# A change to a kernel

A Trainium2 kernel in raw Bass. Each change is traced through the code before it is run; then its result is given, and at the end why.

## The inputs

From the reference program:

~~~python
D_MODEL = 1024
BATCH = 1
SEQ = 512
DEPTH = 2
GRID_W = 64
CTX_LEN = 256
HEAD_DIM = 64
MIX_W = D_MODEL
POOL_W = MIX_W // 4
POOL_WINDOWS = (2, 4, 8, 16)
POOL_GW = POOL_W // len(POOL_WINDOWS)
ATT_W = MIX_W // 2
ATT_HEADS = ATT_W // HEAD_DIM
ATT_KV_HEADS = max(1, ATT_HEADS // 4)
ATT_GROUP = ATT_HEADS // ATT_KV_HEADS
ATT_KV_W = ATT_KV_HEADS * HEAD_DIM
WINDOW = 128
ATT_BLOCK = 128
HG_VW = MIX_W - POOL_W - ATT_W
HG_HEADS = HG_VW // HEAD_DIM
HG_DK = HEAD_DIM
HG_DV = HEAD_DIM
HG_KW = HG_HEADS * HG_DK
HG_CHUNK = 64
IN_SIZES = (POOL_W, ATT_W, ATT_KV_W, ATT_KV_W, HG_KW, HG_KW, HG_KW, HG_VW, HG_VW)
IN_W = sum(IN_SIZES)
D_FF = 4 * D_MODEL
ROPE_BASE = 10000.0
EPS = 1e-6
NEG_BIG = -1e30
kernel_name = "hybrid_pool_swa_hgrn2_prefix_dit"
_drawn_inputs = setup_inputs
def setup_inputs(seed: int = 0) -> dict:
    key = jax.random.key(seed)
    ks = jax.random.split(key, 20)
    nrm = lambda k, shape, s: jax.random.normal(k, shape, jnp.float32) * s
    return {
        'x': nrm(ks[0], (BATCH, SEQ, D_MODEL), 1.0),
        'c': nrm(ks[1], (BATCH, D_MODEL), 1.0),
        'ctx': nrm(ks[2], (BATCH, CTX_LEN, D_MODEL), 1.0),
        'c_ctx': nrm(ks[3], (D_MODEL,), 1.0),
        'w_ada': nrm(ks[4], (DEPTH, D_MODEL, 6 * D_MODEL), D_MODEL ** -0.5),
        'b_ada': nrm(ks[5], (DEPTH, 6 * D_MODEL), 0.02),
        'norm1_w': 1.0 + nrm(ks[6], (DEPTH, D_MODEL), 0.1),
        'w_in': nrm(ks[7], (DEPTH, D_MODEL, IN_W), D_MODEL ** -0.5),
        'pool_w': nrm(ks[8], (DEPTH, len(POOL_WINDOWS), POOL_GW, POOL_GW), POOL_GW ** -0.5),
        'pool_scale': 1.0 + nrm(ks[9], (DEPTH, POOL_W), 0.1),
        'attn_sink': nrm(ks[10], (DEPTH, ATT_HEADS), 0.5),
        'hg_lower': nrm(ks[11], (DEPTH, 2, HG_KW), 0.5),
        'hg_norm_w': 1.0 + nrm(ks[12], (DEPTH, HG_DV), 0.1),
        'w_out': nrm(ks[13], (DEPTH, MIX_W, D_MODEL), MIX_W ** -0.5),
        'norm2_w': 1.0 + nrm(ks[14], (DEPTH, D_MODEL), 0.1),
        'w_mlp1': nrm(ks[15], (DEPTH, D_MODEL, D_FF), D_MODEL ** -0.5),
        'w_mlp2': nrm(ks[16], (DEPTH, D_FF, D_MODEL), D_FF ** -0.5),
        'final_norm_w': 1.0 + nrm(ks[17], (D_MODEL,), 0.1),
    }
def setup_inputs(seed=0):
    import zlib
    import numpy as np
    out = dict(_drawn_inputs(seed))
    spreads = {}
    factors = {'attn_sink': 8.0, 'hg_lower': 8.0}
    for name, (base, spread) in spreads.items():
        noise = np.random.default_rng([zlib.crc32(name.encode()), seed]).standard_normal(out[name].shape)
        drawn = base * np.exp(spread * noise) if base else spread * noise
        out[name] = __import__('jax').numpy.asarray(drawn.astype(out[name].dtype))
    for name, factor in factors.items():
        out[name] = (out[name] * factor).astype(out[name].dtype)
    return out
~~~

## The kernel

This version passes the check below. Parts that the changes do not touch are left out, as marked.

~~~python
from contextlib import ExitStack
import numpy as np
import concourse.bass as bass
from concourse import mybir
F32, F16, BF16, U8 = mybir.dt.float32, mybir.dt.float16, mybir.dt.bfloat16, mybir.dt.uint8
ALU = mybir.AluOpType
ACT = mybir.ActivationFunctionType
AX_X = mybir.AxisListType.X
P = 128
D = 1024
KC = D // P
LAT, CTX = 512, 256
TOK = LAT + CTX
NB = TOK // P
LB = LAT // P
DEPTH = 2
HD = 64
# ... lines 18 to 26 left out
UNSCALE = 1.0 / (W_SCALE * A_SCALE)
UNSCALE2 = 1.0 / (W_SCALE * H_SCALE)
RING = 4
AHEAD = 2
UNIT = KC * P
N_IN, N_OUT, N_UP, N_DOWN = 18, KC, FU, KC * (FF // D)
ADA_BLOCKS = 6 * D // 512
IN_ORDER = [("pool", 0), ("pool", 1), ("ff", 0), ("ff", 1), ("fb", 0), ("fb", 1), ("qh", 0), ("qh", 1),
            ("ih", 0), ("ih", 1), ("k", 0), ("va", 0), ("q", 0), ("q", 1), ("q", 2), ("q", 3), ("gh", 0), ("gh", 1)]
# ... lines 36 to 41 stand in the diff
    def weight():
        nonlocal w
        if w < DEPTH * (N_IN + N_OUT + N_UP + N_DOWN):
# ... lines 45 to 51 left out
    for _ in range(AHEAD):
# ... lines 53 to 58 left out
        for _ in range(N_OUT):
            weight()
        for _ in range(N_UP):
# ... lines 62 to 87 left out
SEG = ((8, 0, LAT), (8 + LAT + 8, LAT, CTX))
# ... lines 89 to 112 left out
    for n, (_, turned) in enumerate(steps):
# ... lines 114 to 118 left out
def build_program(nc, stream, xin, small_in, masks_in, out):
    stack = ExitStack()
    with stack:
# ... lines 122 to 126 left out
        act_hi = sb("act_hi", [P, KC, TOK], F16)
        act_lo = sb("act_lo", [P, KC, TOK], F16)
        arena = sb("arena", [P, FU * TOK + 64])
        stage = sb("stage", [P, RING, UNIT])
        w_hi = sb("w_hi", [P, RING, UNIT], F16)
        w_lo = sb("w_lo", [P, RING, UNIT], F16)
# ... lines 133 to 138 left out
        rst = sb("rst", [P, TOK])
# ... lines 140 to 151 left out
        dec = sb("dec", [P, 2, NB])
# ... lines 153 to 155 left out
        ident, ones, pair_ones = sm("ident"), sm("ones"), sm("pair_ones")
        hid = arena[:, 0:FU * TOK].bitcast(F16).rearrange("p (h u t) -> p h u t", h=2, u=FU)
        h32 = arena[:, 0:KC * TOK].rearrange("p (k t) -> p k t", k=KC)
# ... lines 159 to 172 left out
        qs = take(2 * TOK).rearrange("p (c t) -> p c t", c=2)
        kk = take(4 * TOK).rearrange("p (d c t) -> p d c t", d=2, c=2)
        cum_f = take(2 * TOK).rearrange("p (c b t) -> p c b t", c=2, b=NB)
        cum_b = take(2 * NB * 129).rearrange("p (c b t) -> p c b t", c=2, b=NB)
# ... lines 177 to 188 left out
        levels = []
# ... lines 190 to 192 left out
        kd = arena[:, 0:2 * TOK].rearrange("p (d t) -> p d t", d=2)
# ... lines 194 to 198 left out
        qi = take(2 * TOK).rearrange("p (d t) -> p d t", d=2)
# ... lines 200 to 202 left out
        sq = relu
        sq_sum = hid32[:, 1, :]
        ps = stack.enter_context(nc.psum_tensor("ps", [P, 8 * 512], F32))
        def bank(b, n=512, at=0):
            return ps[:, b * 512 + at:b * 512 + at + n]
        stage_full = [sem(f"stage_full{i}") for i in range(RING)]
        stage_taken = [sem(f"stage_taken{i}") for i in range(RING)]
        hi_ready = sem("hi_ready")
        unit_used = sem("unit_used")
# ... lines 212 to 215 left out
        sq_ready, sq_added, sq_used = sem("sq_ready"), sem("sq_added"), sem("sq_used")
        rst_log, rst_ready = sem("rst_log"), sem("rst_ready")
        h_scaled, h32_ready, hhi_ready, act_ready = sem("h_scaled"), sem("h32_ready"), sem("hhi_ready"), sem("act_ready")
# ... lines 219 to 225 stand in the diff
        S = [{n: sem(f"{n}_{l}") for n in names} for l in range(DEPTH)]
        block = stack.enter_context(nc.Block())
        def tokens(l):
            return TOK if l < DEPTH - 1 else LAT
        def parts(t):
            return [(0, LAT)] + ([(LAT, CTX)] if t == TOK else [])
# ... lines 232 to 254 left out
        def norm_tokens(idx):
            return LAT if idx == NORMS - 1 or idx == 2 * DEPTH - 1 else TOK
        @block.sync
        def _(sp):
# ... lines 259 to 265 left out
            for k in range(KC):
                sp.wait_ge(out_ready, k + 1)
                sp.dma_start(out[k * P:(k + 1) * P, :], h32[:, k, 0:LAT]).then_inc(out_sent, 16)
            sp.wait_ge(out_sent, 16 * KC)
        @block.scalar
        def _(act):
            act.dma_start(x[:, :, :], xin.rearrange("(k p) t -> p k t", p=P)).then_inc(x_here, 16)
            act.dma_start(masks32, masks_in).then_inc(masks_here, 16)
            def split_hi(w, i=0, per_w=0, per_n=0):
                n, more = place(W_AT, w, i, per_w, per_n)
                act.wait_ge(stage_full[n % RING], 16 * (n // RING + 1) + 16 * more * i)
                if w >= RING:
                    act.wait_ge(unit_used, w - RING + 1 + per_w * i)
                act.activation(w_hi[:, w % RING, :], stage[:, n % RING, :], ACT.Copy, scale=W_SCALE).then_inc(hi_ready, 1)
            def ada_copy(b, i=0, per_n=0):
                n, more = place(A_AT, 4 * b + 3, i, 4, per_n)
                act.wait_ge(stage_taken[n % RING], n // RING + 1 + more * i)
                if b > 0:
                    act.wait_ge(ada_cols, b + i)
                act.activation(ada_row[:, :], bank(6), ACT.Copy).then_inc(ada_copied, 1)
            act.wait_ge(small_here, 16)
            act.activation(sig_c[:, :, :], sm("c").rearrange("p (k v) -> p k v", v=2), ACT.Sigmoid).then_inc(setup_a, 1)
            act.wait_ge(setup_v, 1)
            act.activation(lwork[:, 0:2, :], lwork[:, 0:2, :], ACT.Exp).then_inc(setup_a, 1)
# ... lines 290 to 297 stand in the diff
            def inverse_rms(idx):
                act.wait_ge(sq_used, idx + 1)
                T = norm_tokens(idx)
                for n, (t0, t) in enumerate(parts(T)):
                    act.activation(rst[:, t0:t0 + t], bank(4 + n, t), ACT.Ln, bias=eps_t[:, 0:1], scale=1.0 / D).then_inc(rst_log, 1)
                    logs[0] += 1
                act.wait_ge(rst_log, logs[0])
                act.activation(rst[:, 0:T], rst[:, 0:T], ACT.Exp, scale=-0.5).then_inc(rst_ready, 1)
            def split_norm(idx):
                T = norm_tokens(idx)
                for k in range(KC):
                    act.wait_ge(h32_ready, idx * KC + k + 1)
# ... lines 310 to 318 stand in the diff
            for w in range(AHEAD):
                split_hi(w)
            for l in range(DEPTH):
                s = S[l]
                T = tokens(l)
                pp = parts(T)
# ... lines 325 to 327 left out
                for i, (name, c) in enumerate(IN_ORDER):
# ... lines 329 to 334 left out
                    if i == 0:
                        act.wait_ge(s["zeroed"], 1)
                    if name == "gh":
                        freed(act, G_IN[l] + IN_ORDER.index(("qh", c)))
                    act.wait_ge(unit_used, W_IN[l] + i + 1)
                    for n, (t0, t) in enumerate(pi):
# ... lines 341 to 356 left out
                        else:
                            ins = act.activation(qa[:, c, t0:t0 + t], src, ACT.Copy, scale=UNSCALE * HD ** -0.5)
                        ins.then_inc(tile_free[g % 2], inc)
                    if i == LOGS_AT:
                        act.wait_ge(s["k_ready"], 4)
                        for gi in range(4):
                            act.activation(gbuf[:, gi, :], gbuf[:, gi, :], ACT.Ln).then_inc(s["g_ready"], 1)
                for c in range(2):
                    act.wait_ge(s["pool_mm"], c + 1)
                    for n, (t0, t) in enumerate(pp):
# ... lines 367 to 372 stand in the diff
                freed(act, G_IN[l] + N_IN - 2)
                freed(act, G_IN[l] + N_IN - 1)
# ... lines 375 to 380 stand in the diff
                            act.wait_ge(s["pv_done"], pt - 1)
                        act.activation(prob_t[:, pt % 2, :], bank(4 + pt % 2), ACT.Copy).then_inc(s["pt_copied"], 1)
                        pt += 1
                    if scored:
                        qn, c = scored
                        n, j, keys, nl = quads[qn]
# ... lines 387 to 393 left out
                        act.activation(prob[:, qn % 2, c, 0:w_], ps[:, b0:b0 + w_], ACT.Exp,
                                       bias=st[:, 0, c:c + 1], accum_out=st[:, 2, c:c + 1]).then_inc(s["exped"], 1)
                        if c == 3:
                            act.wait_ge(s["esink_in"], qn + 1)
                            act.activation(st[:, 3, :], st[:, 1, :], ACT.Exp).then_inc(s["esink"], 1)
                    if step in outputs:
                        _, n, products = outputs[step]
# ... lines 401 to 425 stand in the diff
                def assemble(c):
                    act.wait_ge(s["diag_copied"], LEVELS * (c + 1))
                    for r in range(2):
                        rows = slice(HD * r, HD * r + HD)
                        act.activation(amat[c][rows, 0:nsp, :, rows].rearrange("p b h t -> p (b h) t"), diag[rows, c, 0:nsp].rearrange("p b h t -> p (b h) t"),
                                       ACT.Copy).then_inc(s["amat_ready"], 1)
                def squares_out(c):
# ... lines 433 to 435 left out
                    for n, (t0, t) in enumerate(pp):
                        act.activation(rst[:, t0:t0 + t], bank(6 + n, t), ACT.Square).then_inc(s["osq"], 1)
                def rms_out(c):
                    act.wait_ge(s["oss"], c + 1)
                    for n, (t0, t) in enumerate(pp):
                        act.activation(rst[:, t0:t0 + t], bank(4 + n, t), ACT.Ln, bias=eps_t[:, 0:1], scale=1.0 / HD).then_inc(s["orst_log"], 1)
                    act.wait_ge(s["orst_log"], (c + 1) * len(pp))
                    act.activation(rst[:, 0:T], rst[:, 0:T], ACT.Exp, scale=-0.5).then_inc(s["orst"], 1)
# ... lines 444 to 451 stand in the diff
                        exps += 1
                        act.wait_ge(s["d_ready"], 4 * exps)
                        for buf in levels[m % 2][0:2]:
                            act.activation(buf[:, 0:T], buf[:, 0:T], ACT.Exp).then_inc(s["e_ready"], 1)
                    if m > 0:
                        c, v = divmod(m - 1, LEVELS + 1)
                        if v < 2:
                            act.wait_ge(s["a_done"], m)
                            src = bank(2 * ((m - 1) % 2), nsp * P).rearrange("p (n t) -> p n t", t=HD)
# ... lines 461 to 465 left out
                        if v == 1:
                            act.activation(diag[:, c, 0:nsp].rearrange("p b h t -> p (b h) t"), src, ACT.Copy).then_inc(s["diag_copied"], 1)
# ... lines 468 to 539 left out
        def _(dve):
            links = [0]
            def link(ins):
                links[0] += 1
                ins.then_inc(dve_chain, 1)
                dve.wait_ge(dve_chain, links[0])
            def split_lo(w, i=0, per_w=0):
                n = W_AT[w] if isinstance(i, int) and per_w == 0 else place(W_AT, w, i, per_w, RING)[0]
                dve.wait_ge(hi_ready, w + 1 + per_w * i)
                dve.scalar_tensor_tensor(out=w_lo[:, w % RING, :], in0=stage[:, n % RING, :], scalar=W_SCALE,
                                         in1=w_hi[:, w % RING, :], op0=ALU.mult, op1=ALU.subtract).then_inc(stage_taken[n % RING], 1)
            def ada_mod(l, b, i=0):
                dve.wait_ge(ada_cols, ADA_BLOCKS * l + b + 1 + i)
                at = SMALL["b_ada"][0] + 48 * l + 4 * b + 4 * i
                dve.tensor_tensor(mod[l][:, bass.ds(4 * b + 4 * i, 4), :], bank(7, 8).rearrange("p (k v) -> p k v", v=2),
                                  small[:, bass.ds(at, 4)].unsqueeze(2).broadcast_to([P, 4, 2]), ALU.add).then_inc(mod_ready, 1)
# ... lines 556 to 566 left out
            dve.tensor_tensor(silu_c[:, :, 0:2], sm("c").rearrange("p (k v) -> p k v", v=2), sig_c[:, :, :], ALU.mult).then_inc(setup_done, 1)
            link(dve.tensor_tensor(lwork[:, 0, :], lwork[:, 0, :], lwork[:, 1, :], ALU.add))
            link(dve.reciprocal(lwork[:, 2, :], lwork[:, 0, :]))
            link(dve.tensor_tensor(lbt[:, 1, 0, :], lwork[:, 1, :], lwork[:, 2, :], ALU.mult))
            link(dve.tensor_scalar(lbt[:, 1, 1, :], lbt[:, 1, 0, :], -1.0, 1.0, ALU.mult, ALU.add))
            link(dve.tensor_scalar(nw64[:, :], small[:, SMALL["norm1"][0]:SMALL["norm1"][0] + 4 * KC], A_SCALE, None, ALU.mult))
            link(dve.tensor_scalar(hgw[:, :], sm("hg_norm"), A_SCALE * UNSCALE, None, ALU.mult))
            link(dve.tensor_scalar(neg_sink[:, :], sm("sink"), -1.0, None, ALU.mult))
            dve.tensor_scalar(psc[:, :], sm("pool_scale"), A_SCALE, None, ALU.mult).then_inc(setup_done, 1)
            dve.wait_ge(masks_here, 16)
# ... lines 577 to 586 stand in the diff
                for v in range(2):
                    link(dve.scalar_tensor_tensor(out=gains[:, 3 * half, :, v], in0=mod[l][:, o + 8:o + 16, v], scalar=1.0,
                                                  in1=nw64[:, 16 * half + 8 * l:16 * half + 8 * l + KC], op0=ALU.add, op1=ALU.mult))
                link(dve.tensor_scalar(gains[:, 3 * half + 1, :, :], mod[l][:, o:o + 8, :], A_SCALE, None, ALU.mult))
            def make_gate(l, half):
# ... lines 592 to 597 stand in the diff
                dve.wait_ge(rst_ready, idx + 1)
                if idx == NORMS - 1:
                    for k in range(KC):
                        dve.scalar_tensor_tensor(out=h32[:, k, 0:T], in0=x[:, k, 0:T], scalar=sm("final", k, 1), in1=rst[:, 0:T],
# ... lines 602 to 609 stand in the diff
                            ins = dve.tensor_scalar(h32[:, k - 1, t0:t0 + t], h32[:, k - 1, t0:t0 + t], gains[:, 3 * half, k - 1, n:n + 1],
                                                    gains[:, 3 * half + 1, k - 1, n:n + 1], ALU.mult, ALU.add)
                            if t0 + t == T:
                                ins.then_inc(h32_ready, 1)
# ... lines 614 to 624 stand in the diff
                    g = G_IN[l] + i
                    split_lo(W_IN[l] + i + AHEAD)
                    pi = parts(in_tokens(l, name))
                    if name in ("ff", "fb"):
                        gi = 2 * (name == "fb") + c
                        freed(dve, g)
                        dve.tensor_scalar(gbuf[:, gi, :], gbuf[:, gi, :], lbt[:, l, 1, gi:gi + 1], lbt[:, l, 0, gi:gi + 1],
                                          ALU.mult, ALU.add).then_inc(s["f_ready"], 1)
                        dve.wait_ge(s["f_ready"], gi + 1)
                        dve.tensor_scalar(kk[:, gi // 2, gi % 2, :], gbuf[:, gi, :], -1.0, 1.0, ALU.mult, ALU.add).then_inc(s["k_ready"], 1)
                    elif name in ("qh", "gh"):
                        for n, (t0, t) in enumerate(pi):
                            sigs += 1
                            dve.wait_ge(s["sig"], sigs)
                            dst, scale = (qs, UNSCALE) if name == "qh" else (gate, hgw[:, l:l + 1])
                            dve.scalar_tensor_tensor(out=dst[:, c, t0:t0 + t], in0=bank(g % 2 + 2 * n, t), scalar=scale, in1=sgt[:, c, t0:t0 + t],
                                                     op0=ALU.mult, op1=ALU.mult).then_inc(tile_free[g % 2], 2 // len(pi))
                    elif name in ("k", "q"):
# ... lines 643 to 647 left out
                        for r, jc in jobs:
# ... lines 649 to 653 left out
                            dve.tensor_tensor(v, rot[r, 0, :], rot[r, 1, :], ALU.add).then_inc(s["roped"], 1)
                            ropes += 1
                            dve.wait_ge(s["roped"], ropes)
# ... lines 657 to 659 left out
                    if 0 <= gi < 4:
                        dve.wait_ge(s["g_ready"], gi + 1)
                        for b in range(NB):
                            dst = cum_f[:, gi % 2, b, :] if gi < 2 else cum_b[:, gi % 2, b, 1:P + 1]
                            ins = dve.tensor_tensor_scan(dst, ones, gbuf[:, gi, b * P:(b + 1) * P], 0.0, ALU.mult, ALU.add)
                            if b < NB - 1:
                                links[0] += 1
                                ins.then_inc(dve_chain, 1)
                        ins.then_inc(s["cum_ready"], 1)
# ... lines 669 to 679 stand in the diff
                        link(dve.tensor_tensor(st[:, 4, :], st[:, 2, :], st[:, 3, :], ALU.add))
                        dve.reciprocal(st[:, 5, :], st[:, 4, :]).then_inc(s["rinv"], 1)
                    if scored:
                        qn, c = scored
                        n, j, keys, nl = quads[qn]
# ... lines 685 to 698 left out
                    if sums:
                        dve.wait_ge(s["rinv"], last + 1)
                        for c in (2, 3):
                            v = prob[:, last % 2, c, 0:P * len(quads[last][2])]
                            dve.tensor_scalar(v, v, stat[:, last % 2, 5, c:c + 1], A_SCALE, ALU.mult, ALU.mult).then_inc(s["normed_v"], 1)
                    if step in outputs:
                        low, n, _ = outputs[step]
# ... lines 706 to 719 stand in the diff
                        dve.wait_ge(s["s_done"], c)
                    done = c * 10 + ds[0] * 5
                    for m in range(1, NB):
                        for d in ds:
# ... lines 724 to 726 left out
                            for h in range(2):
                                r = slice(HD * h, HD * h + HD)
# ... lines 729 to 731 left out
                                else:
                                    ins = dve.scalar_tensor_tensor(out=state[r, d, cur, r], in0=state[r, d, prev, r], scalar=dec[r, d, prev:prev + 1],
                                                                   in1=src, op0=ALU.mult, op1=ALU.add)
                                ins.then_inc(s["st_ready" if h else "st_half"], 1)
                        done += len(ds)
                        dve.wait_ge(s["st_half"], done)
                        dve.wait_ge(s["st_ready"], done)
                def gate_out(c):
                    dve.wait_ge(s["osq"], (c + 1) * len(pp))
                    for n, (t0, t) in enumerate(pp):
                        dve.tensor_tensor(gate[:, c, t0:t0 + t], bank(6 + n, t), gate[:, c, t0:t0 + t], ALU.mult).then_inc(s["og"], 1)
                def scale_out(c):
                    dve.wait_ge(s["og"], (c + 1) * len(pp))
                    dve.wait_ge(s["orst"], c + 1)
                    dve.tensor_tensor(gate[:, c, 0:T], gate[:, c, 0:T], rst[:, 0:T], ALU.mult).then_inc(s["oy"], 1)
# ... lines 747 to 753 stand in the diff
                    if c < 2:
                        ek, eq, km, qm = levels[m % 2]
                        if m >= 2:
                            dve.wait_ge(s["a_done"], m - 1)
                        if v < LEVELS:
# ... lines 759 to 761 left out
                            for side in range(2):
                                o, e_, k_ = (b.rearrange("p (b s t) -> p b s t", s=2, t=h)[:, :, side] for b in (km[:, 0:T], ek[:, 0:T], kk[:, side, c, 0:T]))
                                dve.tensor_tensor(o, e_, k_, ALU.mult).then_inc(s["m_ready"], 1)
                            for hh in range(2):
                                r = slice(HD * hh, HD * hh + HD)
                                dve.tensor_tensor(qm[r, hh, 0:T], qs[r, c, 0:T], eq[r, 0:T], ALU.mult).then_inc(s["m_ready"], 1)
                        else:
                            dve.tensor_tensor(km[:, 0:T], kk[:, 0, c, 0:T], kk[:, 1, c, 0:T], ALU.add).then_inc(s["m_ready"], 2)
                            for hh in range(2):
                                r = slice(HD * hh, HD * hh + HD)
                                dve.tensor_copy(qm[r, hh, 0:T], qs[r, c, 0:T]).then_inc(s["m_ready"], 1)
# ... lines 773 to 817 left out
                def down(i, last=False):
                    for j in range(8):
                        if not (last and j >= 8 - AHEAD):
                            split_lo(W_DOWN[l] + j + AHEAD, i, 8)
                        if j % 4 == 3:
                            g = G_DOWN[l] + j // 4
                            dve.wait_ge(unit_used, W_DOWN[l] + j + 1 + 8 * i)
                            for n, (t0, t) in enumerate(pp):
                                xs = x[:, bass.ds(2 * i + j // 4, 1), t0:t0 + t]
                                dve.scalar_tensor_tensor(out=xs, in0=bank(g % 2 + 2 * n, t).unsqueeze(1),
                                                         scalar=gains[:, 5, bass.ds(2 * i + j // 4, 1), n], in1=xs,
                                                         op0=ALU.mult, op1=ALU.add).then_inc(tile_free[g % 2], 2 // len(pp))
# ... lines 830 to 842 left out
        def _(pool):
            links = [0]
            def link(ins):
                links[0] += 1
                ins.then_inc(pool_chain, 1)
                pool.wait_ge(pool_chain, links[0])
# ... lines 849 to 858 stand in the diff
                for k in range(KC):
                    pool.wait_ge(hhi_ready, KC * idx + k + 1)
                    pool.tensor_tensor(act_lo[:, k, 0:T], h32[:, k, 0:T], act_hi[:, k, 0:T], ALU.subtract).then_inc(act_ready, 1)
            pool.wait_ge(small_here, 16)
            for l in range(DEPTH):
                s = S[l]
                T = tokens(l)
                pp = parts(T)
# ... lines 867 to 869 left out
                pool.wait_ge(act_ready, KC * (2 * l + 1))
# ... lines 871 to 876 left out
                pool.memset(cum_b[:, 1, :, 0:1], 0.0).then_inc(s["zeroed"], 1)
                for c in range(2):
# ... lines 879 to 889 left out
                    for r, buf in ((slice(0, HD), a), (hi_rows, b)):
# ... lines 891 to 895 left out
                        ins = pool.tensor_tensor(pa[r, c, 8:PADW - 8], buf[r, 8:PADW - 8], pa[r, c, 8:PADW - 8], ALU.subtract)
                        if r.start == 0:
                            link(ins)
                        else:
                            ins.then_inc(s["pool_diff"], 1)
                            pool.wait_ge(s["pool_diff"], c + 1)
                for c in range(2):
                    pool.wait_ge(s["pool_hi"], c + 1)
                    pool.tensor_tensor(act_lo[:, c, 0:T], pa[:, c, 0:T], act_hi[:, c, 0:T], ALU.subtract).then_inc(s["pool_lo"], 1)
                pool.wait_ge(s["pool_lo"], 2)
                pool.memset(state[:, :, :, :], 0.0).then_inc(s["state_zero"], 1)
                quads = quads_of(l < DEPTH - 1)
                for qn, (n, j, keys, nl) in enumerate(quads):
                    pool.wait_ge(s["rinv"], qn + 1)
                    for c in (0, 1):
                        v = prob[:, qn % 2, c, 0:P * len(keys)]
# ... lines 912 to 920 stand in the diff
                        continue
                    h = P >> (v + 1)
                    if m >= 2:
                        pool.wait_ge(s["m_ready"], 4 * (m - 1))
                    ek, eq = (b[:, 0:T].rearrange("p (b n s t) -> p b n s t", b=nsp, s=2, t=h) for b in levels[m % 2][0:2])
                    f, g_ = (b[:, c, 0:nsp, 0:P].rearrange("p b (n s t) -> p b n s t", s=2, t=h) for b in (cum_f, cum_b))
                    shape = [P, nsp, P // (2 * h), h]
                    f_mid = f[:, :, :, 0, h - 1:h].broadcast_to(shape)
                    g_mid = g_[:, :, :, 1, 0:1].broadcast_to(shape)
# ... lines 930 to 935 stand in the diff
                def up(i):
                    for j in range(4):
                        u = 4 * i + j
# ... lines 939 to 946 left out
        def _(pe):
            def product(w, g, T, moving, k0, start, stop, i=0, per_w=0, per_n=0, per_g=0):
                n, more = place(W_AT, w, i, per_w, per_n)
                pe.wait_ge(stage_taken[n % RING], n // RING + 1 + more * i)
                if start and g >= 2:
                    pe.wait_ge(tile_free[g % 2], 2 * (g // 2) + per_g * i)
                hi, lo = moving
                for k in range(KC):
                    wh, wl = (b[:, w % RING, k * P:(k + 1) * P] for b in (w_hi, w_lo))
                    for which, (wt, m) in enumerate(((wh, hi), (wh, lo), (wl, hi))):
                        for b, (t0, t) in enumerate(parts(T)):
                            mm = pe.matmul(bank(g % 2 + 2 * b, t), wt, m[:, k0 + k, t0:t0 + t], start=(start and k == 0 and which == 0),
# ... lines 959 to 965 stand in the diff
                    pe.wait_ge(stage_taken[n % RING], n // RING + 1)
# ... lines 967 to 981 stand in the diff
                pe.wait_ge(tile_free[g % 2], 2 * (g // 2))
                for b in range(NB):
                    dst = bank(g % 2 + 2 * (b >= LB), P, P * (b % LB))
                    for k in range(KC):
                        wh, wl = (q[:, w % RING, k * P:(k + 1) * P] for q in (w_hi, w_lo))
                        ah, al = (q[:, k, b * P:(b + 1) * P] for q in (act_hi, act_lo))
                        for which, (st, mv) in enumerate(((ah, wh), (ah, wl), (al, wh))):
                            mm = pe.matmul(dst, st, mv, start=(k == 0 and which == 0), stop=(k == KC - 1 and which == 2), skip_group_check=True)
                mm.then_inc(unit_used, 1)
            def ada_unit(a, i=0, per_n=0, per_a=0):
                n, more = place(A_AT, a, i, per_a, per_n)
                pe.wait_ge(stage_full[n % RING], 16 * (n // RING + 1) + 16 * more * i)
# ... lines 994 to 996 left out
                for e in range(4):
                    mm = pe.matmul(bank(6, 256, 256 * q)[32 * e:32 * e + 32, :], silu_c[:, 4 * kh + e, :], stage[:, n % RING, 256 * e:256 * e + 256],
                                   start=(kh == 0), stop=(kh == 1), skip_group_check=True)
                mm.then_inc(stage_taken[n % RING], 1)
# ... lines 1001 to 1003 left out
            def ada_transpose(b, i=0):
                pe.wait_ge(ada_copied, b + 1 + i)
                if b > 0:
                    pe.wait_ge(mod_ready, b + i)
                for q in range(4):
                    mm = pe.matmul(bank(7, 2, 2 * q), ada_row[:, q * P:(q + 1) * P], sm("sel"), start=True, stop=True, skip_group_check=True)
# ... lines 1010 to 1018 stand in the diff
                mm = pe.matmul(bank(6 + n % 2)[HD * j:HD * j + HD, :], va[:, keys[ki], HD * j:HD * j + HD], prob_t[:, m % 2, :],
                               start=(ki == 0), stop=(ki == len(keys) - 1), skip_group_check=True)
                mm.then_inc(s["pv_done"], 1)
            act = (act_hi, act_lo)
# ... lines 1023 to 1029 left out
            for l in range(DEPTH):
# ... lines 1031 to 1053 left out
                for c in range(2):
                    pe.wait_ge(s["pool_diff"], c + 1)
                    for b, (t0, t) in enumerate(pp):
                        mm = pe.matmul(bank(2 * c + b, t), sm("pool_w", (2 * l + c) * P, P), pa[:, c, SEG[b][0]:SEG[b][0] + t], start=True, stop=True,
                                       skip_group_check=True)
                    mm.then_inc(s["pool_mm"], 1)
                quads = quads_of(l < DEPTH - 1)
# ... lines 1061 to 1066 left out
                for scored, turned in attention_steps(quads):
# ... lines 1068 to 1089 left out
                    for qn, ki in turned:
# ... lines 1091 to 1095 left out
                        for c in range(4):
                            mm = pe.transpose(bank(4 + pt % 2, P, P * c), prob[:, qn % 2, c, P * ki:P * ki + P], ident)
# ... lines 1098 to 1100 left out
                nsp = T // P
                pe.wait_ge(s["o_lo"], len(quads) // 2)
                def turn_keys(c, d):
# ... lines 1104 to 1106 left out
                    for b in range(NB):
                        mm = pe.transpose(bank(inter_bank(c, d), P, b * P), kd[:, d, b * P:b * P + P], ident)
                    mm.then_inc(s["kt_tr"], 1)
                def own_states(c, d):
                    pe.wait_ge(s["kt_copied"], 2 * c + d + 1)
                    for m in range(NB - 1):
                        b = (F_ORDER, B_ORDER)[d][m]
                        mm = pe.matmul(bank(own_bank(c, d), P, m * P), kt[:, d, b, :], hv[:, c, b, :], start=True, stop=True, skip_group_check=True)
                    mm.then_inc(s["p_done"], 1)
                def from_states(c):
# ... lines 1117 to 1123 left out
                    for b in range(nsp):
                        for d, order in enumerate((F_ORDER, B_ORDER)):
                            if b != order[0]:
                                mm = pe.matmul(bank(6 + (b >= LB), P, P * (b % LB)), state[:, d, b, :], qi[:, d, b * P:b * P + P],
                                               start=False, stop=False, skip_group_check=True)
                    mm.then_inc(s["s_done"], 1)
                def from_weights(c):
                    pe.wait_ge(s["amat_ready"], 2 * (c + 1))
                    pe.wait_ge(s["off_copied"], c + 1)
                    for b in range(nsp):
                        dst = bank(6 + (b >= LB), P, P * (b % LB))
                        for h in range(2):
                            r = slice(HD * h, HD * h + HD)
                            mm = pe.matmul(dst[r, :], hv[:, c, b, r], amat[c][:, b, h, :], start=False, stop=True, skip_group_check=True)
                    mm.then_inc(s["o_done"], 1)
                def head_squares(c):
                    pe.wait_ge(s["osq"], (c + 1) * len(pp))
                    pe.wait_ge(s["st_ready"], 20)
                    for b, (t0, t) in enumerate(pp):
                        mm = pe.matmul(bank(4 + b, t), pair_ones, rst[:, t0:t0 + t], start=True, stop=True, skip_group_check=True)
                    mm.then_inc(s["oss"], 1)
# ... lines 1145 to 1147 left out
                    own_states(0, d)
                for m in range(2 * (LEVELS + 1)):
                    v = m % (LEVELS + 1)
# ... lines 1151 to 1156 stand in the diff
                            k0, q0 = b * P + HD * half, b * P + HD * (1 - half if v == 0 else half)
                            mm = pe.matmul(bank(2 * (m % 2), P * nsp)[HD * half:HD * half + HD, b * P:b * P + P], km[:, k0:k0 + HD], qm[:, :, q0:q0 + HD],
                                           start=True, stop=True, skip_group_check=True)
                    mm.then_inc(s["a_done"], 1)
# ... lines 1161 to 1169 left out
                        own_states(1, 1)
                        from_weights(0)
                    if m == 12:
# ... lines 1173 to 1179 stand in the diff
                        taken(pe, s, 2 * (LEVELS + 1) - 1)
                    if k == 3:
                        head_squares(1)
                    if k == 6:
                        pe.wait_ge(s["oy_lo"], 1)
                    if k == 7:
                        pe.wait_ge(s["oy_lo"], 2)
                first_products(W_OUT[l], G_OUT[l], T, mixed)
# ... lines 1188 to 1218 left out
def _constants():
# ... lines 1220 to 1241 left out
    levels = np.zeros((P, 8, HD))
# ... lines 1243 to 1276 left out
        at, n = SMALL[name]
# ... lines 1278 to 1306 left out
~~~

## The check

Each version is built for the chip and then run in the instruction-level simulator with its race detector on. The run must end, and the outputs must be finite and agree with the reference within bounds. A version can fail by a data race, a semaphore race, a deadlock, NaN or inf, wrong values, a read of memory that it has not written, or a refusal by the build. The simulator fills memory that was never written with NaN and refuses most reads of bytes that still belong to an earlier tile.

## Change 1, to the kernel above

~~~diff
--- before.py
+++ after.py
@@ -36,6 +36,7 @@
 TOKEN_MAJOR = ("ih", "va")
 LOGS_AT = 8
 SUMS_AT = 9
+KEYS_STEP, QUERIES_STEP = -6, -2
 CTX_NEEDED_LAST = ("ff", "fb", "ih", "k", "va")
 def plan_stream():
     out, w, a = [], 0, 0
@@ -219,7 +220,7 @@
         hid32_ready, hidhi_ready, hid_ready = sem("hid32_ready"), sem("hidhi_ready"), sem("hid_ready")
         out_ready, out_sent = sem("out_ready"), sem("out_sent")
         dve_chain, pool_chain = sem("dve_chain"), sem("pool_chain")
-        names = ("zeroed pool_diff pool_mm pool_y pool_hi pool_lo state_zero sig f_ready k_ready g_ready roped cum_ready "
+        names = ("zeroed rows_zero pool_diff pool_mm pool_y pool_hi pool_lo state_zero sig f_ready k_ready g_ready roped cum_ready "
                  "scores negmax exped esink_in esink rinv normed normed_v pt_done pt_copied pv_done o_hi o_lo "
                  "e_inter w_inter kt_tr kt_copied p_done st_half st_ready s_done d_ready e_ready m_ready a_done off_half off_copied "
                  "diag_copied amat_ready o_done osq og oss orst_log orst oy oy_hi oy_lo").split()
@@ -290,8 +291,8 @@
             logs = [0]
             def square(idx, k, buf):
                 T = norm_tokens(idx)
-                if idx > 0 or k >= 2:
-                    act.wait_ge(sq_added, KC * idx - 1 + k)
+                if not isinstance(k, int) or k >= 2:
+                    act.wait_ge(sq_added, (KC - 1) * idx - 1 + k)
                 xs = x[:, k, 0:T] if isinstance(k, int) else x[:, bass.ds(k, 1), 0:T]
                 dst = sq[:, buf, 0:T] if isinstance(k, int) else sq[:, buf:buf + 1, 0:T]
                 act.activation(dst, xs, ACT.Square).then_inc(sq_ready, 1)
@@ -310,9 +311,9 @@
                     act.activation(act_hi[:, k, 0:T], h32[:, k, 0:T], ACT.Copy).then_inc(hhi_ready, 1)
             act.wait_ge(setup_done, 1)
             act.wait_ge(x_here, 16)
-            for k in range(KC):
-                square(0, k, k % 2)
             for b in range(4):
+                for k in range(3 * b, min(3 * b + 3, KC)):
+                    square(0, k, k % 2)
                 if b == 3:
                     inverse_rms(0)
                 ada_copy(b)
@@ -367,6 +368,25 @@
                         act.activation(pa[:, c, t0:t0 + t], bank(2 * c + n, t), ACT.Copy, scale=psc[:, 2 * l + c:2 * l + c + 1]).then_inc(s["pool_y"], 1)
                     act.wait_ge(s["pool_y"], (c + 1) * len(pp))
                     act.activation(act_hi[:, c, 0:T], pa[:, c, 0:T], ACT.Copy).then_inc(s["pool_hi"], 1)
+                nsp = T // P
+                def between_keys(c):
+                    if c == 0:
+                        act.wait_ge(s["state_zero"], 1)
+                    else:
+                        act.wait_ge(s["p_done"], 2 * c)
+                    for b in range(NB):
+                        act.activation(kd[:, 0, b * P:b * P + P], cum_f[:, c, b, :], ACT.Exp, bias=cum_f[:, c, b, P - 1:P], scale=-1.0).then_inc(s["e_inter"], 1)
+                    act.activation(kd[:, 1, :].rearrange("p (b t) -> p b t", b=NB), cum_b[:, c, :, 0:P], ACT.Exp).then_inc(s["e_inter"], 1)
+                def between_queries(c):
+                    if c > 0:
+                        act.wait_ge(s["s_done"], c)
+                    act.activation(qi[:, 0, 0:T].rearrange("p (b t) -> p b t", t=P), cum_f[:, c, 0:nsp, :], ACT.Exp).then_inc(s["e_inter"], 1)
+                    for b in range(nsp):
+                        act.activation(qi[:, 1, b * P:b * P + P], cum_b[:, c, b, 0:P], ACT.Exp, bias=cum_b[:, c, b, P:P + 1], scale=-1.0).then_inc(s["e_inter"], 1)
+                    if c > 0:
+                        act.wait_ge(s["st_ready"], 10)
+                    act.activation(dec[:, 0, :], cum_f[:, c, :, P - 1], ACT.Exp).then_inc(s["e_inter"], 1)
+                    act.activation(dec[:, 1, :], cum_b[:, c, :, P], ACT.Exp).then_inc(s["e_inter"], 1)
                 quads = quads_of(l < DEPTH - 1)
                 key_blocks = [len(q[2]) for q in quads]
                 act.wait_ge(s["cum_ready"], 4)
@@ -375,6 +395,10 @@
                 pt = 0
                 outputs = outputs_of(quads)
                 for step, (scored, turned) in enumerate(attention_steps(quads)):
+                    if step == KEYS_STEP + 4 * len(quads):
+                        between_keys(0)
+                    if step == QUERIES_STEP + 4 * len(quads):
+                        between_queries(0)
                     for _ in turned:
                         act.wait_ge(s["pt_done"], pt + 1)
                         if pt >= 2:
@@ -401,25 +425,6 @@
                         act.wait_ge(s["pv_done"], products)
                         act.activation(act_hi[:, 2:6, n * P:n * P + P], bank(6 + n % 2).rearrange("p (c t) -> p c t", c=4),
                                        ACT.Copy).then_inc(s["o_hi"], 1)
-                nsp = T // P
-                def between_keys(c):
-                    if c == 0:
-                        act.wait_ge(s["state_zero"], 1)
-                    else:
-                        act.wait_ge(s["p_done"], 2 * c)
-                    for b in range(NB):
-                        act.activation(kd[:, 0, b * P:b * P + P], cum_f[:, c, b, :], ACT.Exp, bias=cum_f[:, c, b, P - 1:P], scale=-1.0).then_inc(s["e_inter"], 1)
-                    act.activation(kd[:, 1, :].rearrange("p (b t) -> p b t", b=NB), cum_b[:, c, :, 0:P], ACT.Exp).then_inc(s["e_inter"], 1)
-                def between_queries(c):
-                    if c > 0:
-                        act.wait_ge(s["s_done"], c)
-                    act.activation(qi[:, 0, 0:T].rearrange("p (b t) -> p b t", t=P), cum_f[:, c, 0:nsp, :], ACT.Exp).then_inc(s["e_inter"], 1)
-                    for b in range(nsp):
-                        act.activation(qi[:, 1, b * P:b * P + P], cum_b[:, c, b, 0:P], ACT.Exp, bias=cum_b[:, c, b, P:P + 1], scale=-1.0).then_inc(s["e_inter"], 1)
-                    if c > 0:
-                        act.wait_ge(s["st_ready"], 10)
-                    act.activation(dec[:, 0, :], cum_f[:, c, :, P - 1], ACT.Exp).then_inc(s["e_inter"], 1)
-                    act.activation(dec[:, 1, :], cum_b[:, c, :, P], ACT.Exp).then_inc(s["e_inter"], 1)
                 def copy_keys(c, d):
                     act.wait_ge(s["kt_tr"], 2 * c + d + 1)
                     act.activation(kt[:, d].rearrange("p b k -> p (b k)"), bank(inter_bank(c, d), TOK), ACT.Copy).then_inc(s["kt_copied"], 1)
@@ -444,8 +449,6 @@
                 def split_out(c):
                     act.wait_ge(s["oy"], c + 1)
                     act.activation(act_hi[:, 6 + c, 0:T], gate[:, c, 0:T], ACT.Copy).then_inc(s["oy_hi"], 1)
-                between_keys(0)
-                between_queries(0)
                 exps = 0
                 for m in range(2 * (LEVELS + 1) + 1):
                     if m < 2 * (LEVELS + 1) and m % (LEVELS + 1) < LEVELS:
@@ -577,10 +580,6 @@
             dve.tensor_copy(masks[:, :, :], masks32[:, 0:4 * P].rearrange("p (v t) -> p v t", v=8)).then_inc(masks_ready, 1)
             dve.tensor_copy(band[:, :], masks32[:, 4 * P:7 * P]).then_inc(masks_ready, 1)
             dve.wait_ge(masks_ready, 2)
-            for b in range(4):
-                ada_mod(0, b)
-            for w in range(AHEAD):
-                split_lo(w)
             def make_gains(l, half):
                 o = 24 * half
                 dve.wait_ge(mod_ready, ADA_BLOCKS * (l + half) + (0 if half else 4))
@@ -592,6 +591,9 @@
                 o = 24 * half + 16
                 dve.wait_ge(mod_ready, ADA_BLOCKS * (l + 1))
                 link(dve.tensor_scalar(gains[:, 3 * half + 2, :, :], mod[l][:, o:o + 8, :], UNSCALE2 if half else UNSCALE, None, ALU.mult))
+            def over_rms(idx, k):
+                T = norm_tokens(idx)
+                dve.tensor_tensor(h32[:, k, 0:T], x[:, k, 0:T], rst[:, 0:T], ALU.mult).then_inc(h_scaled, 1)
             def norm(idx):
                 T = norm_tokens(idx)
                 half = idx % 2
@@ -602,8 +604,8 @@
                                                  op0=ALU.mult, op1=ALU.mult).then_inc(out_ready, 1)
                     return
                 for k in range(KC + 1):
-                    if k < KC:
-                        dve.tensor_tensor(h32[:, k, 0:T], x[:, k, 0:T], rst[:, 0:T], ALU.mult).then_inc(h_scaled, 1)
+                    if k < KC and idx > 0:
+                        over_rms(idx, k)
                     if k > 0:
                         dve.wait_ge(h_scaled, KC * idx + k)
                         for n, (t0, t) in enumerate(parts(T)):
@@ -614,11 +616,21 @@
                             else:
                                 links[0] += 1
                                 ins.then_inc(dve_chain, 1)
+            for b in range(3):
+                ada_mod(0, b)
+            dve.wait_ge(rst_ready, 1)
+            for k in range(KC):
+                over_rms(0, k)
+            ada_mod(0, 3)
+            make_gains(0, 0)
+            for w in range(AHEAD):
+                split_lo(w)
             for l in range(DEPTH):
                 s = S[l]
                 T = tokens(l)
                 pp = parts(T)
-                make_gains(l, 0)
+                if l > 0:
+                    make_gains(l, 0)
                 norm(2 * l)
                 sigs = ropes = 0
                 for i, (name, c) in enumerate(IN_ORDER):
@@ -669,11 +681,20 @@
                 make_gate(l, 0)
                 dve.wait_ge(dve_chain, links[0])
                 dve.wait_ge(s["cum_ready"], 4)
+                nsp = T // P
+                def between(c):
+                    dve.wait_ge(s["e_inter"], (c + 1) * (NB + nsp + 4))
+                    for d in range(2):
+                        dve.tensor_tensor(kd[:, d, :], kd[:, d, :], kk[:, d, c, :], ALU.mult).then_inc(s["w_inter"], 1)
+                    for d in range(2):
+                        dve.tensor_tensor(qi[:, d, 0:T], qi[:, d, 0:T], qs[:, c, 0:T], ALU.mult).then_inc(s["w_inter"], 1)
                 quads = quads_of(l < DEPTH - 1)
                 outputs = outputs_of(quads)
                 for step, (scored, turned) in enumerate(attention_steps(quads)):
                     last = step // 4 - 1
                     sums = step % 4 == 0 and 0 <= last < len(quads)
+                    if step == 4 * len(quads) + 2:
+                        between(0)
                     if sums:
                         st = stat[:, last % 2]
                         dve.wait_ge(s["esink"], last + 1)
@@ -706,14 +727,7 @@
                         dve.wait_ge(s["o_hi"], low + 1)
                         dve.tensor_tensor(act_lo[:, 2:6, n * P:n * P + P], bank(6 + n % 2).rearrange("p (c t) -> p c t", c=4),
                                           act_hi[:, 2:6, n * P:n * P + P], ALU.subtract).then_inc(s["o_lo"], 1)
-                nsp = T // P
                 dve.wait_ge(s["pv_done"], sum(len(q[2]) for q in quads))
-                def between(c):
-                    dve.wait_ge(s["e_inter"], (c + 1) * (NB + nsp + 4))
-                    for d in range(2):
-                        dve.tensor_tensor(kd[:, d, :], kd[:, d, :], kk[:, d, c, :], ALU.mult).then_inc(s["w_inter"], 1)
-                    for d in range(2):
-                        dve.tensor_tensor(qi[:, d, 0:T], qi[:, d, 0:T], qs[:, c, 0:T], ALU.mult).then_inc(s["w_inter"], 1)
                 def states(c, ds):
                     dve.wait_ge(s["p_done"], 2 * c + ds[-1] + 1)
                     if c > 0 and ds[0] == 0:
@@ -747,7 +761,6 @@
                 def split_out(c):
                     dve.wait_ge(s["oy_hi"], c + 1)
                     dve.tensor_tensor(act_lo[:, 6 + c, 0:T], gate[:, c, 0:T], act_hi[:, 6 + c, 0:T], ALU.subtract).then_inc(s["oy_lo"], 1)
-                between(0)
                 exps = 0
                 for m in range(2 * (LEVELS + 1) + 1):
                     c, v = divmod(m, LEVELS + 1)
@@ -849,10 +862,10 @@
             def add_squares(idx):
                 T = norm_tokens(idx)
                 link(pool.memset(sq_sum[:, 0:T], 0.0))
-                for k in range(KC):
+                for k in range(KC - 1):
                     pool.wait_ge(sq_ready, KC * idx + k + 1)
                     if k > 0:
-                        pool.wait_ge(sq_added, KC * idx + k)
+                        pool.wait_ge(sq_added, (KC - 1) * idx + k)
                     pool.tensor_tensor(sq_sum[:, 0:T], sq_sum[:, 0:T], sq[:, k % 2, 0:T], ALU.add).then_inc(sq_added, 1)
             def norm(idx):
                 T = norm_tokens(idx)
@@ -912,9 +925,6 @@
                         pool.tensor_scalar(v, v, stat[:, qn % 2, 5, c:c + 1], A_SCALE, ALU.mult, ALU.mult).then_inc(s["normed"], 1)
                 nsp = T // P
                 pool.wait_ge(s["pv_done"], sum(len(q[2]) for q in quads))
-                for _, _, _, q in levels:
-                    link(pool.memset(q[HD:P, 0, :], 0.0))
-                    link(pool.memset(q[0:HD, 1, :], 0.0))
                 for m in range(2 * (LEVELS + 1)):
                     c, v = divmod(m, LEVELS + 1)
                     if v == LEVELS:
@@ -930,6 +940,11 @@
                     for o, x_, y_ in ((ek[:, :, :, 0], f_mid, f[:, :, :, 0]), (ek[:, :, :, 1], g_[:, :, :, 1], g_mid),
                                       (eq[:, :, :, 0], g_mid, g_[:, :, :, 0]), (eq[:, :, :, 1], f[:, :, :, 1], f_mid)):
                         pool.tensor_tensor(o, x_, y_, ALU.subtract).then_inc(s["d_ready"], 1)
+                    if m < 2:
+                        pool.wait_ge(s["d_ready"], 4 * (m + 1))
+                        link(pool.memset(levels[m][3][HD:P, 0, :], 0.0))
+                        pool.memset(levels[m][3][0:HD, 1, :], 0.0).then_inc(s["rows_zero"], 1)
+                        pool.wait_ge(s["rows_zero"], m + 1)
                 pool.wait_ge(s["o_done"], 2)
                 add_squares(2 * l + 1)
                 norm(2 * l + 1)
@@ -959,7 +974,7 @@
                                            stop=(stop and k == KC - 1 and which == 2), skip_group_check=True)
                 mm.then_inc(unit_used, 1)
             def normed(norms):
-                return lambda k: pe.wait_ge(act_ready, KC * norms + k + 1)
+                return lambda k, lo: pe.wait_ge(act_ready if lo else hhi_ready, KC * norms + k + 1)
             def first_products(w, g, T, before):
                 for u in range(2):
                     n = W_AT[w + u]
@@ -967,15 +982,16 @@
                     if g >= 2:
                         pe.wait_ge(tile_free[(g + u) % 2], 2 * ((g + u) // 2))
                 for k in range(KC):
-                    before(k)
-                    for u in range(2):
-                        wh, wl = (b[:, (w + u) % RING, k * P:(k + 1) * P] for b in (w_hi, w_lo))
-                        for which, (wt, m) in enumerate(((wh, act_hi), (wh, act_lo), (wl, act_hi))):
-                            for b, (t0, t) in enumerate(parts(T)):
-                                mm = pe.matmul(bank((g + u) % 2 + 2 * b, t), wt, m[:, k, t0:t0 + t], start=(k == 0 and which == 0),
-                                               stop=(k == KC - 1 and which == 2), skip_group_check=True)
-                        if k == KC - 1:
-                            mm.then_inc(unit_used, 1)
+                    for lo in range(2):
+                        before(k, lo)
+                        for u in range(2):
+                            wh, wl = (b[:, (w + u) % RING, k * P:(k + 1) * P] for b in (w_hi, w_lo))
+                            for wt, m in ((wh, act_lo),) if lo else ((wh, act_hi), (wl, act_hi)):
+                                for b, (t0, t) in enumerate(parts(T)):
+                                    mm = pe.matmul(bank((g + u) % 2 + 2 * b, t), wt, m[:, k, t0:t0 + t], start=(k == 0 and wt is wh and m is act_hi),
+                                                   stop=(k == KC - 1 and lo == 1), skip_group_check=True)
+                            if k == KC - 1 and lo:
+                                mm.then_inc(unit_used, 1)
             def product_tokens(w, g):
                 n = W_AT[w]
                 pe.wait_ge(stage_taken[n % RING], n // RING + 1)
@@ -1010,9 +1026,12 @@
                 mm.then_inc(ada_cols, 1)
             def norm(idx):
                 T = norm_tokens(idx)
-                pe.wait_ge(sq_added, KC * (idx + 1))
+                pe.wait_ge(sq_added, (KC - 1) * (idx + 1))
                 for b, (t0, t) in enumerate(parts(T)):
-                    mm = pe.matmul(bank(4 + b, t), ones, sq_sum[:, t0:t0 + t], start=True, stop=True, skip_group_check=True)
+                    pe.matmul(bank(4 + b, t), ones, sq_sum[:, t0:t0 + t], start=True, stop=False, skip_group_check=True)
+                pe.wait_ge(sq_ready, KC * (idx + 1))
+                for b, (t0, t) in enumerate(parts(T)):
+                    mm = pe.matmul(bank(4 + b, t), ones, sq[:, (KC - 1) % 2, t0:t0 + t], start=False, stop=True, skip_group_check=True)
                 mm.then_inc(sq_used, 1)
             def value_product(s, m, n, j, keys, ki):
                 pe.wait_ge(s["pt_copied"], m + 1)
@@ -1151,6 +1170,8 @@
                     pe.wait_ge(s["m_ready"], 4 * (m + 1))
                     if m >= 2:
                         taken(pe, s, m - 2)
+                    if m < 2:
+                        pe.wait_ge(s["rows_zero"], m + 1)
                     km, qm = levels[m % 2][2:]
                     for b in range(nsp):
                         for half in range(2):
@@ -1173,7 +1194,9 @@
                         head_squares(0)
                         from_states(1)
                 from_weights(1)
-                def mixed(k):
+                def mixed(k, lo):
+                    if lo:
+                        return
                     if k == 0:
                         pe.wait_ge(s["pool_lo"], 2)
                         taken(pe, s, 2 * (LEVELS + 1) - 2)
~~~

### Trace

1. Hunks in order.
 - Constants `KEYS_STEP, QUERIES_STEP = -6, -2`, and a per-layer semaphore `rows_zero`.
 - ACT `square`: condition and threshold on `sq_added` (buffer `sq`).
 - ACT prologue: squares spread over the ada loop.
 - ACT: `between_keys`/`between_queries` move up, and their c=0 calls go inside the attention loop (`kd`, `qi`, `dec`, `e_inter`).
 - DVE prologue: `ada_mod(0, 3)`, `split_lo`, `make_gains(0, 0)` reordered; `over_rms(0, k)` pulled out of `norm` (`h32`, `h_scaled`).
 - DVE: `between(0)` moves into attention at step 4·len+2 (`w_inter`).
 - Pool: seven adds, not eight; zeroing of `levels[.][3]` moves behind the first differences.
 - PE: `first_products` splits hi and lo passes; `norm` adds the eighth square by matmul in banks 4 and 5; `rows_zero` wait; `mixed(k, lo)`.

2. Squares, norm 0. Pool's `range(KC - 1)` increments `sq_added` 7 times. ACT k=0,1 have no wait. k=2 waits -1+2=1, so square 0 has left `sq[:, 0]`. k=4 waits 3, so square 2 is added. k=7 waits 6: squares 0 to 5 are added, and buffer 1 last held k=5. Pool never reads square 7; PE reads it from `sq[:, (KC - 1) % 2]`, which is buffer 1, after `sq_ready` 8. Who writes it before that read? ACT's square 7, the eighth increment. Sound.

3. Norm idx=1 and up. For a register k, or an integer k of 2 or more, the wait is 7·idx-1+k. idx=2, k=1 gives 14, k=2 gives 15 (one add of this norm), k=7 gives 20. Each matches the buffer's previous add. Integer k of 0 or 1 at idx>0 no longer waits. Does that race with the last readers? As squares, buffer 0 was last read by Pool's k=6 add, and buffer 1 by PE. ACT passed `act.wait_ge(sq_used, idx + 1)` of the previous norm, and PE incremented `sq_used` after `wait_ge(sq_added, 7·(idx+1))` and the buffer 1 matmul. Both reads are therefore ordered before any later ACT write.

4. PE accumulation in `norm`. Bank 4 gets start=True, bank 5 start=True, then both start=False. The Trainium skill's PSUM page says a first matmul clears its bank's bits and later ones without the flag accumulate where the bits are set. The regions are identical columns and no other matmul intervenes. `mm` is defined in the second loop, and its increment covers the last matmul; the skill's tensor-engine page says matmuls complete in program order. Sum = 7 terms + square 7: complete.

5. ACT prologue. b=0: k=0..2; b=1: 3..5; b=2: 6,7; b=3: `range(9, 8)`, empty. All eight come once, before `ada_copy(2)`. Could PE's `norm(0)` now wait on squares sitting behind an `ada_copy` that needs PE? Its call site (lines 1023 to 1029) is left out. The unchanged order `inverse_rms(0)` then `ada_copy(3)` forces `norm(0)` before transpose 3. If it stood after block 0's and 1's units and transposes, everything resolves: squares 6 and 7 need only `ada_copy(1)`. A call ahead of block 1's units would hang, and no printed line shows one.

6. DVE prologue. `ada_mod` 0..2, then `rst_ready` 1, then eight `over_rms`. PE's transpose 3 needs `mod_ready` 3, already given. `rst_ready` needs ACT `inverse_rms(0)`, ahead of `ada_copy(3)`, so it does not depend on `ada_mod(0, 3)`. `make_gains(0, 0)` waits `mod_ready` 4, after `ada_mod(0, 3)`. `split_lo(0)` and `(1)` wait `hi_ready`, issued by ACT after the ada copies: no cycle. `norm(0)` skips `over_rms` for idx 0; `h_scaled` stands at 8, thresholds 1..8; idx=1 then goes 9..16.

7. Is the arena free when `over_rms(0)` writes `h32`? `masks32` is consumed before `wait_ge(masks_ready, 2)`. `ada_row` is still live for `ada_copy(3)`, and its allocation is not printed. `x` was loaded before the squares, and `rst_ready` carries that order to DVE. No printed alias conflicts.

8. `first_products`. k=0, lo=0: waits `hhi_ready` (ACT wrote `act_hi` chunk 0), then wh·hi with start (identity tests hold), then wl·hi. lo=1: waits `act_ready`, then wh·lo. k=7, lo=1: stop, and `unit_used` for u=0 then u=1. The three products per chunk are kept; start occurs once per bank. After the loop `act_ready` reached 8 per norm, so later products are covered. `mixed` returns at lo after the same waits at lo=0, which already include the lo halves such as `oy_lo`.

9. `between_keys(0)` at step 4·len-6. It waits `state_zero`, which Pool raises before its quad loop, after `pool_lo` 2; no dependence on later attention. It reads `cum_f`, `cum_b` after `cum_ready` 4 on ACT. Counts: keys NB+1=7, queries 1+nsp+2; total NB+nsp+4, equal to `between`'s wait (16 in layer 0, 14 in the last). DVE at step 4·len+2 waits on ACT at step 4·len-2; ACT reached that point on earlier DVE work, so no cycle shows. The step must exist: `attention_steps` is left out. `sums` at step 4·len normalises the last quad, whose transposes and value products must come later; that makes further steps plausible.

10. Does `kd` or `qi` overlap live attention data? `kd` is arena 0..1535, guarded by `state_zero`, which ends the pool buffers' use. `qi`'s offset depends on left-out lines 194 to 198, so it stays unproven, though no printed line places `qa`, `prob` or `prob_t` there. `qs` and `kk` as DVE reads: the `qs` writes raise `tile_free`, on which PE waits before later products and scores; `kk` goes via `k_ready`, ACT's `g_ready` and back to DVE. Those reads are ordered without `pv_done`. `dec` for layer 1 follows layer 0's reads by a whole MLP.

11. Zero rows. m=0: Pool writes differences, waits `d_ready` 4, zeroes `levels[0][3][HD:P, 0]` and `[0:HD, 1]`, `rows_zero` 1. m=1: likewise, 2. The first memset is linked, so `rows_zero` covers both. DVE writes only rows `HD*hh`.. of half hh, disjoint partitions. PE waits `rows_zero` m+1 for m<2; from m=2 the zeros persist, since nothing printed rewrites those rows. Pool still follows `pv_done`, so attention data under `levels` stays protected.

12. Weighing. No printed line yields a fault. The riskiest new access is ACT's `qi`/`kd` write during attention, with `act.wait_ge(s["state_zero"], 1)` closing the `kd` part; left-out residues are `qi`'s placement, the PE `norm(0)` call site and the attention step count. The forecast is a pass.

Verdict before the run: it passes the check (chance of passing: 80 in 100).

### Result

The version passed the check.

## Why change 1 passed

A near version failed with a data race:

~~~text
RaceCondition: Serialization hazard (Pool instruction with Q7 core 4 writing SBUF partitions 64-79 then Pool instruction with Q7 core 0 writing SBUF partitions 64-79): the earlier instruction is Pool instruction #92 and engine Pool is only synchronized with Pool instructions through #88 when the current instruction issues; two Q7 cores both reading, or both writing, the same 16 SBUF partitions at the same time can corrupt data and hang the Pool engine (seen on trn2 hardware). Make the Pool engine wait for the earlier instruction's completion before it issues the current one.
Earlier instruction:
[cut]
~~~

From that version to this one:

~~~diff
--- before.py
+++ after.py
@@ -942,6 +942,8 @@
                         pool.tensor_tensor(o, x_, y_, ALU.subtract).then_inc(s["d_ready"], 1)
                     if m < 2:
+                        pool.wait_ge(s["d_ready"], 4 * (m + 1))
                         link(pool.memset(levels[m][3][HD:P, 0, :], 0.0))
                         pool.memset(levels[m][3][0:HD, 1, :], 0.0).then_inc(s["rows_zero"], 1)
+                        pool.wait_ge(s["rows_zero"], m + 1)
                 pool.wait_ge(s["o_done"], 2)
                 add_squares(2 * l + 1)
~~~

The easiest place to break is Pool's zeroing, now placed behind the differences. For m=0 four `pool.tensor_tensor(o, x_, y_, ALU.subtract)` write all partitions, starting at 0, so core 4 serves partitions 64-79. The memset of `levels[m][3][HD:P, 0, :]` starts at partition 64, so there core 0 serves 64-79. The buffers differ; the shared partitions are what matters.

The rule comes from the message: two Q7 cores both writing the same 16 partitions need a completion wait between their instructions. The Trainium skill's GPSIMD page supports its premise: consecutive Pool instructions do not hold the cores together.

The line that keeps it right is `pool.wait_ge(s["d_ready"], 4 * (m + 1))`. Without it, the near version was refused: core 4, then core 0, on 64-79, with the earlier instruction #92 and Pool synchronized only through #88. The gap of four fits the four subtracts, so #92 is likely the last of them; the message, as cut, names no source line.

The added wait on `rows_zero` follows a memset starting at partition 0, whose cores match those of the next full-range subtract. The message shows no fault there; a version with only one of the two waits is not run.

On a chip. No chip run of this version is shown, and a pass in the simulator leaves that open.

The trace in hindsight. The forecast was right, but the deciding risk was only brushed. Step 11 recites "waits `d_ready` 4" and checks bytes and rows; it never asks which Q7 core serves partitions 64-79 before and after the memset's start moves to 64.

Step 3 is false in "Each matches the buffer's previous add". For idx=2, count 13 is the previous norm's k=5 add, in buffer 1; buffer 0's last add is count 14. For k=1, 14 is a buffer 0 add; buffer 1's is 13. Step 3's own `sq_used` argument closes both.

Steps 5, 7, 9 and 10 leaned on left-out lines: the `norm(0)` call, `ada_row`, the step count, `qi`'s place. The pass settles these for the simulator.

To carry over. When Pool instructions are moved next to others with a different start partition, count the Q7 cores from each start, and look for a completion wait wherever two cores write the same 16 partitions, even in different buffers.
